# Transformer block with indexed attention, retention, gated projections and RMS norm

A Trainium2 kernel in Tile, and a series of changes to it. Each change is traced through the code, then its result is given.

The kernel streams weight tiles from DRAM, splits each into a high and a low `F32R` part, and multiplies them on the tensor engine, either with three matmuls per tile in `gemms` or with the seven products of `gemm_pair`. Every few matmuls call `step`, which runs delayed work from `soon` (queued by `later`) and then one entry of `todo`, so vector, scalar and GpSimd work and DMAs are interleaved at fixed step counts. Most 128 by 512 operands share the 70 slots of tag "u", wider ones the 5 slots of tag "b", and PSUM results the 8 banks of tag "p". Intermediate results that do not fit are parked in DRAM tensors such as `rr` and `rq` and loaded back. The tile framework records which tile each instruction reads and writes, adds the semaphore waits, and reuses a slot only after the last recorded access.

## The inputs

The reference program's inputs, by name, type and shape:

~~~text
x: float32 [1, 512, 2048]
p: float32 [1, 1, 512, 256]
positions: int32 [1, 512]
w_in: float32 [1, 2048, 13392]
norm_gain: float32 [1, 2048]
w_a_out: float32 [1, 1024, 2048]
w_b_out: float32 [1, 1024, 2048]
w_o: float32 [1, 2048, 2048]
ret_gn_gain: float32 [1, 1024]
w_ple: float32 [1, 256, 2048]
w_ple_gate: float32 [1, 2048, 2048]
rel_bias: float32 [32, 8]
final_gain: float32 [2048]
~~~

## The kernel

This version passes the check below. Parts that the changes do not touch are left out, as marked.

~~~python
import collections
import contextlib
import heapq
import math
import concourse.bass as bass
import concourse.tile as tile
from concourse import mybir
F32 = mybir.dt.float32
F32R = mybir.dt.float32r
BF = mybir.dt.bfloat16
I32 = mybir.dt.int32
AF = mybir.ActivationFunctionType
OP = mybir.AluOpType
L = 512
D = 2048
KT = D // 128
NH = 8
NT = L // 128
EPS = 1e-6
NEG = -1e30
TOFF = [0, 128, 384, 768]
JOFF = [0, 512, 1024]
IOFF = [0, 0, 256, 640]
TWO_PI_INV = 1.0 / (2.0 * math.pi)
ROUND = 12582912.0
PI_A, PI_B = 6.25, 0.03125
PI_C = 0.00193500518798828125
PI_D = 2.0 * math.pi - PI_A - PI_B - PI_C
PI_CLAMP = 3.1415925
def block_kernel(tc, xT, pT, posb, posq, w_in, w_v, w_ik, w_a, w_b, w_o, w_ple, w_gate,
# ... lines 31 to 33 left out
    with contextlib.ExitStack() as ctx:
        cp = ctx.enter_context(tc.tile_pool(name="consts", bufs=1))
        up = ctx.enter_context(tc.tile_pool(name="slots", bufs=U_BUFS))
        bp = ctx.enter_context(tc.tile_pool(name="big", bufs=BIG_BUFS))
        wp = ctx.enter_context(tc.tile_pool(name="weights", bufs=W_BUFS))
        sm = ctx.enter_context(tc.tile_pool(name="small", bufs=8))
        pp = ctx.enter_context(tc.tile_pool(name="psum", bufs=8, space=bass.MemoryType.PSUM))
        dp = ctx.enter_context(tc.tile_pool(name="dram", bufs=1, space=bass.MemoryType.DRAM))
        if MANUAL:
            ctx.enter_context(tc.manual_schedule())
        def U(name, dt=F32):
            return up.tile([128, L], dt, name=name, tag="u")
        def B(name, dt=F32):
            return bp.tile([128, 1280], dt, name=name, tag="b")
        def P(name):
            return pp.tile([128, L], F32, name=name, tag="p")
        def S(name, n):
            return sm.tile([128, n], F32, name=name, tag=f"s{n}")
        def tok(t):
            return slice(128 * t, 128 * t + 128)
# ... lines 54 to 60 left out
        def raw(src, k0, nk, cols, plus=None):
            raws.append((src, k0, nk, cols, plus))
            return len(raws) - 1
        def block(src, chunks, cols=128):
            ids, k0 = [], 0
            for nk in chunks:
                ids.append(len(units))
                units.append((raw(src, k0, nk, cols), None, nk, cols))
                k0 += nk
            return ids
# ... lines 71 to 78 left out
        def view(t, nk, cols):
            return t.rearrange("p a c -> p (a c)")[:, 0:nk * cols].rearrange("p (a c) -> p a c", c=cols)
        def add_block(r, b):
            src, k0 = b
            pool.dma_start(out=raw_tiles[r], in_=src[:, k0:k0 + 8, :], accum_op=OP.add)
        def load_to(n):
            need = max((u[0] for u in units[:n]), default=-1) + 1
            while state["raw"] < need:
# ... lines 87 to 90 left out
                else:
                    t = wp.tile([128, 8, 128], F32, name="wraw", tag="wraw", bufs=RAW_BUFS)
# ... lines 93 to 97 left out
        def split_to(n):
            while state["split"] < min(n, len(units)):
# ... lines 100 to 105 left out
                if i in in_raws:
                    t = wp.tile([128, 2, 512], F32R, name="whl", tag="wraw", bufs=RAW_BUFS)
# ... lines 108 to 110 left out
                else:
                    h, l = (view(wp.tile([128, 8, 128], F32R, name=n, tag=n), nk, cols) for n in ("wh", "wl"))
                act.activation(h, raw, AF.Copy)
                def rest(r=r, plus=plus, l=l, raw=raw, h=h):
# ... lines 115 to 117 left out
                    if isinstance(plus, int):
                        dve.tensor_add(raw, raw, view(raw_tiles[plus], nk, cols))
                    elif plus is not None:
                        add_block(r, plus)
                unfinished[r] = rest
                later(1, rest)
                loaded[i] = (h, l)
                state["split"] += 1
        todo = collections.deque()
        bg = collections.deque()
        soon = []
        tick = [0, 0]
        def later(n, f):
            if n <= 0:
                return f()
            tick[1] += 1
            heapq.heappush(soon, (tick[0] + n, tick[1], f))
        def step():
            tick[0] += 1
            while soon and soon[0][0] <= tick[0]:
                heapq.heappop(soon)[2]()
            f = todo.popleft() if todo else None
            if f is not None:
                f()
            elif bg and tick[0] % state["rate"] == 0:
                bg.popleft()()
        def drain():
            while todo or soon:
                step()
        def ksteps(ids):
            return [(i, k) for i in ids for k in range(units[i][2])]
        def gemms(jobs, ahead=None, order=None, each=None):
            pss = [P(j[4]) for j in jobs]
            seqs = [ksteps(j[0]) for j in jobs]
            late = order is not None
            order = order or range(len(seqs[0]))
            for s in order:
                for ps, seq, (_, w, parts, c, _) in zip(pss, seqs, jobs):
                    i, k = seq[s]
                    if k == 0:
                        split_to(i + (ahead or AHEAD) - (late and s > 0))
                        load_to(i + AHEAD + LOADS)
                    h, l = loaded[i]
                    a, b = parts[s][0][:, c], parts[s][1][:, c]
                    o = ps[:w.stop - w.start, c]
                    pe.matmul(o, h[:, k, w], a, start=(s == order[0]), stop=False)
                    pe.matmul(o, h[:, k, w], b, start=False, stop=False)
                    pe.matmul(o, l[:, k, w], a, start=False, stop=(s == order[-1]))
                    step()
                if each is not None:
                    each(s)
            return pss
        ALL = slice(0, L)
        def gemm(ids, parts, name, c=ALL, order=None):
            return gemms([(ids, slice(0, 128), parts, c, name)], order=order)[0]
        LO, HI = slice(0, 256), slice(256, 512)
        PRODUCTS = ("s3", "a11", "a12", "s4", "s2", "a22", "s1")
        def gemm_pair(ids, X, done, late=False, each=None, e_raw=False):
            p, v, q, r = (P("ps_" + n) for n in ("p", "v", "q", "r"))
            E = {}
            def copy(n, src):
                if not e_raw:
                    E[n] = U(n)
                else:
                    j = ("pv", "e1", "e2", "e3").index(n)
                    if j % 2 == 0:
                        E["t", j // 2] = wp.tile([128, 2, 512], F32, name="e", tag="wraw", bufs=RAW_BUFS)
                    E[n] = E["t", j // 2][:, j % 2, :]
                act.activation(E[n], src, AF.Copy)
            def out(f, x, y, i, c):
                t = U("e_t")
                f(t, x, y)
                done(t[:, LO], t[:, HI], i, c)
            def last():
                copy("e3", p)
                out(dve.tensor_sub, p, E["pv"], 1, HI)
                out(dve.tensor_add, r, E["e3"], 1, LO)
            after = {
                0: lambda: copy("pv", v),
                1: lambda: copy("e1", p),
                2: lambda: out(dve.tensor_sub, q, E["e1"], 0, LO),
                4: lambda: copy("e2", p),
                5: lambda: out(dve.tensor_sub, v, E["e2"], 0, HI),
                6: last,
            }
            banks = (v, p, q, r, p, v, p)
            runs = [(n, range(8), True) for n in range(7)]
            if late:
                runs[0:2] = [(n, range(7), False) for n in (0, 1)] + [(n, (7,), True) for n in (0, 1)]
            count = 0
            for n, ks, end in runs:
                i, o = ids[n], banks[n]
                if ks[0] == 0:
                    split_to(i + AHEAD - (late and n == 1))
                    load_to(i + AHEAD + LOADS)
                parts = (1, 0) if n in (4, 6) else (0, 1)
                for part in parts:
                    w, c = loaded[i][part], (ALL, LO)[part]
                    for k in ks:
                        pe.matmul(o[:, c], w[:, k], X[PRODUCTS[n]][k][:, c], start=(n < 4 and part == 0 and k == 0),
                                  stop=(part == parts[1] and k == 7), skip_group_check=True)
                        count += 1
                        if count % 2 == 0:
                            step()
                if end and n in after:
                    after[n]()
                if end and each is not None:
                    each(n)
        def combos(lo, hi, name, keep=None):
            X = {n: [None] * 8 for n in PRODUCTS}
            T = {}
            def parts(n, k, src, sign=1.0):
# ... lines 230 to 235 left out
                to = keep and keep(n, k)
                if to is None:
                    X[n][k] = t
                else:
                    later(6, lambda: sp.dma_start(to, t.bitcast(F32)))
            def sums(k):
                x, y = lo(k), hi(k)
                t1, t2 = T[k] = U("t1"), U("t2")
                dve.tensor_sub(t2[:, LO], x[:, LO], x[:, HI])
                dve.tensor_sub(t1[:, LO], x[:, HI], y[:, HI])
                dve.tensor_sub(t1[:, HI], x[:, LO], t1[:, LO])
                dve.tensor_sub(t2[:, HI], y[:, LO], t1[:, HI])
# ... lines 248 to 261 left out
        X_STEPS = 4
        K8 = (8, 8)
        col = lambda g, m: w_in[g + m]
        AQ, AK, AZ, IQ, RQ, RK, RZ, GA, GB = 0, 8, 16, 24, 32, 40, 48, 56, 72
# ... lines 266 to 269 left out
        for h in range(NH):
            u_r.append(block_pair(col(RQ, h), col(RK, h)))
            for n in (2 * h, 2 * h + 1):
                g, m = ((GB, 2 * n), (GA, 2 * n - 16))[n >= 8]
                u_g.append(block_pair(col(g, m), col(g, m + 1)))
        u_rz = [block_pair(col(RZ, m), col(RZ, m + 1)) for m in range(0, NH, 2)]
        u_qk = [block_pair(col(AQ, h), col(AK, h)) for h in range(NH)]
        u_az = [block_pair(col(AZ, h), col(AZ, h + 1)) for h in range(0, NH, 2)]
        u_wb = [block(w_b[m], (8,)) for m in range(16)]
        PAIRED = [m + 8 * i for m in range(8) for i in range(2)]
        u_wa = {m: block(w_a[m], (8,)) for m in PAIRED}
        u_d = [block_pair(w_o[m], w_o[m + 8]) for m in range(8)]
        u_p = [block(w_ple[:, 8 * q:8 * q + 8], (8,)) for q in range(MF // 4)]
        u_e = [block_pair(w_gate[m], w_gate[m + 1]) for m in range(0, MF, 2)]
        u_t = block(w_gt[0], (2,) * 3 + (1,) * 10, 512), block(w_pt[0], (1, 1), 512)
        in_raws.update(u_t[0][3:3 + IN_RAWS])
        g_sb = cp.tile([128, 40], F32, name="g_sb")
        sp.dma_start(g_sb, gains)
        ng, fg, gn = g_sb[:, 0:16], g_sb[:, 16:32], g_sb[:, 32:40]
        xs = []
        for k in range(KT):
            if k in (1, 2, 4, 8, 12):
                load_to(state["raw"] + 1)
            if k < 10:
                t = U("xk")
                sp.dma_start(t, xT[:, k, :])
                xs.append(t)
            elif k % 2 == 0:
                t = B("xk2")
                sp.dma_start(t[:, 0:1024].rearrange("p (a c) -> p a c", a=2), xT[:, k:k + 2, :])
                xs += [t[:, 0:512], t[:, 512:1024]]
        cs = cp.tile([128, 130], F32, name="cs")
        ident, invf, halfpi = cs[:, 0:128], cs[:, 128:129], cs[:, 129:130]
        pos_i = U("pos_i", I32)
        posq_i = cp.tile([128, 128], I32, name="posq_i")
        tb = cp.tile([128, 65], F32, name="tb")
        ones = cp.tile([128, 16], F32, name="ones")
        dve.memset(ones, 1.0)
        mhalf = cp.tile([128, 16], F32, name="mhalf")
        dve.memset(mhalf, -0.5)
        hparts = []
        acc = [None, None]
        acc_b = [None]
        def rms_acc(src, k, c=ALL):
            i = k % 2
            if acc[i] is None:
                if i == 0 or acc_b[0] is None:
                    acc_b[0] = B("acc")
                acc[i] = acc_b[0][:, L * i:L * i + L]
                act.activation(acc[i][:, c], src, AF.Square)
            else:
                sq = U("sq")
                act.activation(sq[:, c], src, AF.Square)
                (pool, dve)[i].tensor_add(acc[i][:, c], acc[i][:, c], sq[:, c])
        warm = U("warm", BF)
        dve.memset(warm, 0.0)
        wact = cp.tile([128, 16], F32, name="wact")
        act.activation(wact, mhalf, AF.Copy)
        ps_w = P("ps_warm")
        for i in range(WARM):
            pe.matmul(ps_w, warm[:, 0:128], warm, start=(i == 0), stop=(i == WARM - 1))
        def x_split(k):
            h = U("hh", F32R)
            l = U("hl", F32R)
            act.activation(h, xs[k], AF.Copy, scale=ng[:, k:k + 1])
            dve.scalar_tensor_tensor(l, xs[k], ng[:, k:k + 1], h.bitcast(F32), op0=OP.mult, op1=OP.subtract)
            hparts.append((h, l))
        def rstd_nat(name, ts=range(NT)):
            ps = P("ps_ms")
            for t in ts:
                pe.matmul(ps[:, t:t + 1], acc[0][:, tok(t)], ones[:, 0:1], start=True, stop=True)
            r = cp.tile([128, NT], F32, name=name)
            c = slice(ts[0], ts[-1] + 1)
            dve.tensor_scalar(r[:, c], ps[:, c], 1.0 / D, EPS, op0=OP.mult, op1=OP.add)
            pool.tensor_tensor(r[:, c], r[:, c], mhalf[:, c], op=OP.pow)
            return r
        def bcast(r, name, ts=range(NT)):
            ps = P("ps_bc")
            for t in ts:
                pe.matmul(ps[:, tok(t)], r[:, t:t + 1].to_broadcast([128, 128]), ident, start=True, stop=True)
            o = U(name)
            c = slice(128 * ts[0], 128 * ts[-1] + 128)
# ... lines 352 to 363 left out
        for k in range(2, KT):
            todo.append(lambda k=k: x_split(k))
            if k in (4, 5):
                todo.append(None)
            if k == 11:
                todo.extend([None] * 5)
        for k in range(KT):
            todo.extend([lambda k=k: rms_acc(xs[k], k), None])
        ps_ikw, ps_iq0 = gemms([(u_ik, slice(0, 80), hparts, ALL, "ps_ikw"),
                                (u_ik, slice(80, 208), hparts, slice(128, L), "ps_iq")], 2)
# ... lines 374 to 381 left out
        R = {}
# ... lines 383 to 385 left out
        def f_sum():
            dve.tensor_add(acc[0], acc[0], acc[1])
        def f_rnat():
            R["nat"] = rstd_nat("r_nat")
            acc[0] = acc[1] = None
            r2w = cp.tile([128, NT], F32, name="r2w")
            dve.tensor_mul(r2w, R["nat"], R["nat"])
            dve.tensor_scalar(r2w, r2w, 2.0 ** -5, None, op0=OP.mult)
            R["r2w"] = r2w
        wq = cp.tile([128, NT, 16], F32, name="wq")
        def f_keys1():
# ... lines 397 to 410 left out
            dve.tensor_scalar(krs, kmv.rearrange("p (t c) -> p t c", c=2)[:, :, 1], EPS, None, op0=OP.add)
            pool.tensor_tensor(krs, krs, mhalf[:, 0:NT], op=OP.pow)
            R["k"] = kn, kmv, krs
        def f_keys2():
# ... lines 415 to 432 left out
        thr = cp.tile([128, 128], F32, name="thr")
        d3 = cp.tile([128, 3, 32], BF, name="d3")
        def f_bcast():
            R["b"] = bcast(R["nat"], "r_b")[0]
        def f_pos():
            rel_i = U("rel_i", I32)
            pool.tensor_tensor(rel_i, pos_i, pos_i[:, 0:1].to_broadcast([128, L]), op=OP.subtract)
            dve.tensor_copy(relf, rel_i)
            pool.tensor_tensor(posq_i, posq_i, pos_i[:, 0:1].to_broadcast([128, 128]), op=OP.subtract)
            dve.tensor_copy(thr, posq_i)
            dve.tensor_scalar(thr, thr, tb[:, 64:65], None, op0=OP.add)
            dl = cp.tile([128, 32], F32, name="dl")
# ... lines 445 to 457 left out
        def f_turns(i):
            ang = R["ang"]
            for c in (PI_A, PI_B, PI_C, PI_D)[2 * i:2 * i + 2]:
                dve.scalar_tensor_tensor(ang, R["kk"], -c, ang, op0=OP.mult, op1=OP.add)
            if i:
                dve.tensor_scalar(ang, ang, PI_CLAMP, -PI_CLAMP, op0=OP.min, op1=OP.max)
        def f_rope2():
            ang = R["ang"]
            st = U("st")
            act.activation(st, ang, AF.Sin)
            dve.scalar_tensor_tensor(ang, ang, -1.0, ang, op0=OP.mult, op1=OP.max)
            ct = U("ct")
            act.activation(ct, ang, AF.Sin, scale=-1.0, bias=halfpi)
            dve.tensor_scalar(st[0:64, :], st[0:64, :], -1.0, None, op0=OP.mult)
            R["ct"], R["st"] = ct, st
        N3 = [None] * 3
        todo.extend(N3 * 3 + [f_sum] + N3 * 3 + [f_rnat] + N3 * 3 + [f_bcast, None, f_keys1] + N3 * 3 + [f_keys2] + N3 * 2 + [f_keys3] + N3 * 2)
        later(80, f_pos)
        later(96, f_rope1)
# ... lines 477 to 479 left out
        def index_score(n, lhsT, t):
# ... lines 481 to 483 left out
            q = lhsT[:, tok(t)]
            pe.matmul(ps[:, :ln], q, ikh[:, :ln], start=True, stop=False)
            pe.matmul(ps[:, :ln], q, ikl[:, :ln], start=False, stop=True)
            rl = U("relu")
            act.activation(rl[:, :ln], ps[:, :ln], AF.Relu)
            if n == 0 and t == 1:
                R["isc"] = B("isc")
            a = R["isc"][:, IOFF[t]:IOFF[t] + ln]
            if n == 0:
                dve.tensor_scalar(a, rl[:, :ln], wq[:, t, n:n + 1], None, op0=OP.mult)
            else:
                dve.scalar_tensor_tensor(a, rl[:, :ln], wq[:, t, n:n + 1], a, op0=OP.mult, op1=OP.add)
        def index_tile(m, ix):
            todo.extend(N3)
            for s in range(2):
                for t in range(1, NT):
                    todo.append(lambda s=s, t=t: index_score(2 * m + s, ix[s], t))
        index_tile(0, ix)
        for m in range(1, 8):
            ix = iq_split(gemm(u_iq[m], hparts, "ps_iq", slice(128, L)))
            index_tile(m, ix)
        def f_masks():
            R["mneg"] = bp.tile([128, 2560], BF, name="mneg", tag="b")
# ... lines 507 to 511 left out
            dve.memset(mneg[0:64, 64:128], NEG)
        todo.append(f_masks)
        state["rate"] = BG_RATES[0]
        def topk_round(t, last):
# ... lines 516 to 522 left out
        scr = dp.tile([NH, 128, 1280], F32, name="scr")
        mnd = dp.tile([128, 1280], F32, name="mnd")
        def mask_store():
            t = B("mf")
            dve.tensor_copy(t, R["mneg"][:, 0:1280])
            later(20, lambda: sp.dma_start(mnd, t))
        bias_e = {}
        def bias_mask(b, i):
            t, gs = b
            ln = 128 * (t + 1)
            if i == 0:
                bias_e[b] = bp.tile([128, 2560], BF, name="mk", tag="b")
            q = 4 * gs[i // 4] + i % 4
            dve.tensor_scalar(bias_e[b][:, ln * i:ln * i + ln], relf[:, :ln], thr[:, q:q + 1], None, op0=OP.is_ge)
# ... lines 537 to 557 left out
        def bias_banks(banks):
            for b, ps in [(b, bias_mm(b)) for b in banks]:
                bias_out(b, ps)
        hd = dp.tile([56, 128, L], F32, name="hd")
        x_at = {(n, k): hd[8 * i + k] for i, n in enumerate(PRODUCTS) for k in range(8)}
        xn = {}
        def xn_load(k):
            for i in (k, k + 8):
                xn[i] = U("xn")
                sp.dma_start(xn[i], xT[:, i, :])
        def xn_norm(k):
            for i in (k, k + 8):
                dve.scalar_tensor_tensor(xn[i], xn[i], ng[:, i:i + 1], R["b"], op0=OP.mult, op1=OP.mult)
# ... lines 571 to 582 left out
        for n in range(0, len(banks), 2):
            two = banks[n:n + 2]
            bg.extend([lambda b=b, i=i: bias_mask(b, i) for b in two for i in range(4 * len(b[1]))])
            bg.append(lambda two=two: later(6, lambda: bias_banks(two)))
        def split(src, name, lag=0):
            h = U(name + "h", F32R)
            l = U(name + "l", F32R)
            later(lag, lambda: act.activation(h, src, AF.Copy))
            later(lag and lag + 1, lambda: dve.tensor_sub(l, src, h.bitcast(F32)))
            return h, l
        def three(o, lhs, rhs, cl, cr):
            pe.matmul(o, lhs[0][:, cl], rhs[0][:, cr], start=True, stop=False)
            pe.matmul(o, lhs[0][:, cl], rhs[1][:, cr], start=False, stop=False)
            pe.matmul(o, lhs[1][:, cl], rhs[0][:, cr], start=False, stop=True)
# ... lines 597 to 612 left out
        def normal(ps, name, t, dt=F32):
            v = U(name, dt)
            act.activation(v, ps, AF.Copy, scale=R["nat"][:, t:t + 1])
            return v
        yd, bd, zd, qd, kd = (dp.tile([NH, 128, L], F32, name=n) for n in ("yd", "bd", "zd", "qd", "kd"))
        vd = dp.tile([2, 7, 128, L], F32, name="vd")
        rd = dp.tile([2, NT, 128, L], F32, name="rd")
        def retention(h):
# ... lines 621 to 626 left out
            E = {}
# ... lines 628 to 638 left out
            def queries():
                E["qt"] = U("qt")
                dve.tensor_mul(E["qt"][:, 0:384].rearrange("p (t q) -> p t q", t=3),
                               E[0][:, 128:].rearrange("p (t q) -> p t q", t=3),
                               dect[:, None, 128:256].to_broadcast([128, 3, 128]))
            def scores():
                ps = E["ps"] = P("ps_rs")
                for t in range(NT):
                    pe.matmul(ps[:, tok(t)], E[1][:, tok(t)], E[0][:, tok(t)], start=True, stop=True)
            def decay():
                at = E["at"] = U("at")
                dve.tensor_mul(at.rearrange("p (t q) -> p t q", t=NT), E["ps"].rearrange("p (t q) -> p t q", t=NT),
                               dect[:, None, 0:128].to_broadcast([128, NT, 128]))
            def turn(src, n):
                ps = P("ps_t")
                for t in range(n):
                    pe.transpose(ps[:, tok(t)], src[:, tok(t)], ident)
                return ps[:, 0:128 * n]
            def keys(i):
                if i == 0:
                    E["pk"] = turn(E[1], 3)
                else:
                    E["kn"] = U("kn")
                    act.activation(E["kn"][:, 0:384], E["pk"], AF.Copy, scale=dect[:, 256:257])
# ... lines 663 to 693 left out
            def scale():
                mv, rs = E["mv"], E["rs"]
                yn = U("yn")
                for t in range(NT):
                    dve.tensor_scalar(yn[:, tok(t)], E["py"][:, tok(t)], mv[:, 2 * t:2 * t + 1], rs[:, t:t + 1],
                                      op0=OP.subtract, op1=OP.mult)
                E["yn"] = yn
# ... lines 701 to 714 left out
        def x_load(count):
            while x_wanted and count:
                n, k = x_wanted.popleft()
                Xh[n][k] = U("h" + n, F32R)
                sp.dma_start(Xh[n][k].bitcast(F32), x_at[n, k])
                count -= 1
# ... lines 721 to 738 left out
        sgb, sga, mbs = (dp.tile([16, 128, L], F32, name=n) for n in ("sgb", "sga", "mbs"))
        def gate_pair(ids, finish):
            t = B("go")
            outs = [t[:, 0:512], t[:, 512:1024]]
            have = [0, 0]
            def done(c0, c1, i, q):
                o = outs[i]
                dve.tensor_add(o[:, q], c0, c1)
                have[i] += 1
                if have[i] == 2:
                    later(1, lambda: finish(i, o))
            gemm_pair(ids, Xh, done)
        def to(dst, func):
            def finish(i, o):
                act.activation(o, o, func)
                act.dma_start(dst[i], o)
            return finish
# ... lines 756 to 761 left out
        for n, u in enumerate(u_rz):
            y = B("y2")
            def b_out(i, o, y=y, n=n):
                act.activation(o, o, AF.Silu)
                pool.tensor_mul(o, o, y[:, L * i:L * i + L])
                pool.dma_start(out=bd[2 * n + i], in_=o)
            def y_load(y=y, n=n):
                for i in range(2):
                    sp.dma_start(y[:, L * i:L * i + L], yd[2 * n + i])
# ... lines 771 to 773 left out
            def qk_out(i, o, h=h):
                if i == 0:
                    act.activation(o, o, AF.Copy, scale=128.0 ** -0.5)
                act.dma_start((qd, kd)[i][h], o)
# ... lines 778 to 780 left out
        def attention_head(h):
            hc = slice(128 * (h % 4), 128 * (h % 4) + 128)
            E = {}
            mx = S("mx", 4)
            sums = S("sums", 4)
            def loads():
                for n, d in (("aq", qd), ("ak", kd)):
                    E[n] = U(n)
                    sp.dma_start(E[n], d[h])
                E["bm"] = B("bm")
                sp.dma_start(E["bm"], scr[h])
            def mask():
                pool.dma_start(out=E["bm"], in_=mnd, accum_op=OP.add)
            def values_load():
                if h % 4 == 0:
                    av[:] = [U("av", F32R) for _ in range(6)] + [U("av3")]
                    for i, t in enumerate(av):
                        sp.dma_start(t.bitcast(F32) if i < 6 else t, vd[h // 4, i])
                E["v"] = av[0:6:2], av[1:6:2], av[6]
            def parts(n):
                E[n + "s"] = split(E[n], n)
            def logits(t):
                ln = 128 * (t + 1)
# ... lines 804 to 806 left out
                else:
                    pe.matmul(ps[:, :ln], E["aq"][:, tok(t)], E["ak"][:, 0:ln], start=True, stop=True)
                lg = E["bm"][:, TOFF[t]:TOFF[t] + ln]
                dve.tensor_tensor_reduce(out=lg, in0=ps[:, :ln], in1=lg, scale=1.0, scalar=-3e38,
                                         op0=OP.add, op1=OP.max, accum_out=mx[:, t:t + 1])
            def exps():
                nm = S("nm", 4)
                dve.tensor_scalar(nm, mx, -1.0, None, op0=OP.mult)
                for t in range(NT):
                    lg = E["bm"][:, TOFF[t]:TOFF[t] + 128 * (t + 1)]
                    act.activation(lg, lg, AF.Exp, bias=nm[:, t:t + 1], accum_out=sums[:, t:t + 1])
            def normalize():
                ri = S("ri", 4)
                dve.reciprocal(ri, sums)
                for t in range(NT):
                    lg = E["bm"][:, TOFF[t]:TOFF[t] + 128 * (t + 1)]
                    act.activation(lg, lg, AF.Copy, scale=ri[:, t:t + 1])
            def turn(i):
                ps = E["pt", i] = P("ps_pt")
                js = [(0, t) for t in range(4)] if i == 0 else [(1, 1), (1, 2), (1, 3), (3, 3)] if i == 1 \
                    else [(2, 2), (2, 3)]
                for n, (j, t) in enumerate(js):
                    pe.transpose(ps[:, tok(n)], E["bm"][:, TOFF[t] + 128 * j:TOFF[t] + 128 * j + 128], ident)
# ... lines 830 to 837 left out
            def low(i):
                n = (512, 384, 256)[i]
                c = slice(JOFF[i], JOFF[i] + n)
                dve.tensor_sub(E["p"][1][:, c], E["pt", i][:, 0:n], E["p"][0][:, c].bitcast(F32))
            seq = [(0, 0, 0)] + [(a, b, j) for j in range(1, NT - 1) for a, b in ((0, 0), (0, 1), (1, 0))] \
                + [(0, 0, 3), (0, 1, 0), (1, 0, 0)]
            def outs(n):
# ... lines 845 to 847 left out
                for i in range(3 * n, min(3 * n + 3, len(seq))):
                    a, b, j = seq[i]
                    if j == NT - 1:
                        pe.matmul(po[:, 384:], E["v"][2][:, hc], E["p3"][:, 0:128], start=False, stop=False)
                    else:
                        pe.matmul(po[:, 128 * j:], E["v"][a][j][:, hc], E["p"][b][:, JOFF[j]:JOFF[j] + L - 128 * j],
# ... lines 854 to 857 left out
            def gate(i):
# ... lines 859 to 863 left out
                else:
                    aparts.append(split(E["z"], "a"))
            steps = [(-18, loads), (-8, mask), (-5, lambda: parts("aq")), (-4, lambda: parts("ak")), (4, values_load)]
            steps += [(n, lambda t=t: logits(t)) for t, n in enumerate((6, 7, 8, 9))]
# ... lines 868 to 875 left out
        def b_load(h):
            t = U("bk")
            sp.dma_start(t, bd[h])
            later(25, lambda: bparts.append(split(t, "b", 1)))
        for n in range(NH // 2):
            if n == NH // 2 - 1:
# ... lines 882 to 889 left out
        def gate_load(m):
            if m < 16:
                gates.append(U("sg"))
                sp.dma_start(gates[-1], sgb[m])
        gate_load(0)
        gate_load(1)
        for h in range(NH):
            for n, f in heads[h]:
                later(max(n + HEAD * h + 10, 0), f)
        def project_b(m):
            gate_load(m + 2)
            pw = gemm(u_wb[m], bparts, "ps_w")
            s = gates.popleft()
            dve.tensor_mul(s, pw, s)
            later(4, lambda: sp.dma_start(mbs[m], s))
# ... lines 905 to 908 left out
        for m in PAIRED:
# ... lines 910 to 917 left out
            if m >= 8:
                todo.extend([lambda k=m - 8, i=i: x_step(k, i) for i in (1, 0, 2, 3)])
        rt = {}
        rparts = [None] * 16
        pparts = []
        rr = dp.tile([16, 128, L], F32, name="rr")
        rq = dp.tile([7 * R_KEPT, 128, L], F32, name="rq")
        r_at = {(n, k): rq[R_KEPT * i + k] for i, n in enumerate(PRODUCTS) for k in range(R_KEPT)}
        Xr, r_step = combos(lambda k: rt[k], lambda k: rt[k + 8], "r", lambda n, k: r_at.get((n, k)))
        def r_store(m):
            for i in (m, m + 8):
                sp.dma_start(rr[i], rt[i])
        def r_parts(k, gap):
            for i in (1, 0, 2, 3):
                todo.append(lambda i=i: r_step(k, i))
                todo.extend([None] * gap)
        def r_load(n, k):
            Xr[n][k] = U("r" + n, F32R)
            sp.dma_start(Xr[n][k].bitcast(F32), r_at[n, k])
        def r_loads(n):
            for k in range(R_KEPT):
                later((9, 24, 40)[max(n - 4, 0)] + k, lambda k=k: r_load(PRODUCTS[n], k))
        def p_load(k):
            t = U("pk")
            sp.dma_start(t, pT[:, k, :])
            later(18, lambda: pparts.append(split(t, "p", 1)))
        for m in range(8):
            x2 = B("x2")
            xc = x2[:, 0:512], x2[:, 512:1024]
            for i in range(2):
                sp.dma_start(xc[i], xT[:, m + 8 * i, :])
                rt[m + 8 * i] = xc[i]
            def done(c0, c1, i, q, xc=xc, e=pool if m < 7 else dve):
                dve.tensor_add(c0, c0, c1)
                e.tensor_add(xc[i][:, q], xc[i][:, q], c0)
            if m:
                todo.extend([None] * 4)
                if m <= R_KEPT:
                    r_parts(m - 1, 6)
                todo.append(lambda m=m: r_store(m - 1))
            if m == 7:
                for k in range(2):
                    later(26 + k, lambda k=k: p_load(k))
                later(30, lambda: r_parts(6, 2))
            gemm_pair(u_d[m], Xm, done, late=(m == 0), each=r_loads if m == 7 else None)
        todo.extend([None] * 3)
        r_parts(7, 0)
        todo.append(lambda: r_store(7))
        r_parts(5, 0)
        pws = []
        for m in range(MF):
            i = u_p[m // 4][0]
            if m % 4 == 0:
                split_to(i + AHEAD)
                load_to(i + AHEAD + LOADS)
            h, l = loaded[i]
            ps = P("ps_pw")
            for k in range(2):
                a, b = pparts[k]
                w = 2 * (m % 4) + k
                pe.matmul(ps, h[:, w], a, start=(k == 0), stop=False)
                pe.matmul(ps, h[:, w], b, start=False, stop=False)
                pe.matmul(ps, l[:, w], a, start=False, stop=(k == 1))
                step()
            t = U("pw")
            act.activation(t, ps, AF.Copy)
            pws.append(t)
        ys = {}
        A, C3 = slice(0, 384), slice(384, 512)
        ypair = {}
        def finish_y(m, s, r):
            if m < Y_APART:
                y = pws[m]
            else:
                if m % 2 == 0:
                    ypair[m // 2] = B("y2")
                y = ypair[m // 2][:, L * (m % 2):L * (m % 2) + L]
            dve.tensor_mul(y, pws[m], s)
            pool.tensor_add(y, y, r)
            later(4, lambda: rms_acc(y, m))
            later(5, lambda: act.activation(y, y, AF.Copy, scale=fg[:, m:m + 1]))
            ys[m] = y
        def r_again(k, big):
            t = B("rl") if big else None
            src = (t[:, 0:L], t[:, L:2 * L]) if big else (U("rl"), U("rl"))
            for i in range(2):
                sp.dma_start(src[i], rr[k + i])
            return src
        def r_split(m, src):
            rparts[m] = split(src, "r", 1)
        def r_back(m):
            if m < MF:
                src = r_again(m, False)
            else:
                ypair[m // 2] = t = B("y2")
                src = t[:, 0:L], t[:, L:2 * L]
                for i in range(2):
                    sp.dma_start(src[i], rr[m + i])
                ys[m], ys[m + 1] = src
            for i in range(2):
                later(R_BACK + 4 * i, lambda i=i: r_split(m + i, src[i]))
        for n in range(MF // 2):
            t = B("go")
            outs = t[:, 0:512], t[:, 512:1024]
            rl = {}
            have = [0, 0]
            def done(c0, c1, i, q, n=n, outs=outs, rl=rl, have=have):
                o = outs[i]
                dve.tensor_add(o[:, q], c0, c1)
                have[i] += 1
                if have[i] == 2:
                    later(1, lambda: act.activation(o, o, AF.Sigmoid))
                    later(2, lambda: finish_y(2 * n + i, o, rl["r"][i]))
            later(20, lambda n=n, rl=rl: rl.update(r=r_again(2 * n, True)))
            if n == MF // 2 - 1:
                for j in range(8):
                    later(R_BACK_AT[j], lambda j=j: r_back(2 * j))
            gemm_pair(u_e[n], Xr, done, e_raw=True)
        pparts.clear()
        for k in range(2):
            later(12 + k, lambda k=k: p_load(k))
        r3 = cp.tile([128, 3], F32, name="r3")
        def b_sum():
            dve.tensor_add(acc[0], acc[0], acc[1])
        def b_rms():
            ps = P("ps_mb")
            pe.matmul(ps[:, 0:1], acc[0][:, C3], ones[:, 0:1], start=True, stop=True)
            dve.tensor_scalar(r3[:, 2:3], ps[:, 0:1], 1.0 / D, EPS, op0=OP.mult, op1=OP.add)
        def turn_r():
            ps = P("ps_rn")
            for j in range(4):
                pe.transpose(ps[:, tok(j)], ys[MF + j][:, C3], ident)
            act.activation(rn, ps, AF.Copy)
        rn, fgn = U("rn"), U("fgn")
        sp.dma_start(fgn, fgb)
        todo.extend([None] * 24 + [b_sum] + [None] * 5 + [b_rms, None, None, turn_r])
        def wide(ids, parts, pss, ms, natural):
            seq = ksteps(ids)
            for s, (i, k) in enumerate(seq):
# ... lines 1057 to 1063 left out
                for ps, j in zip(pss, ms):
                    if natural:
                        pe.matmul(ps, a, h[:, k], start=first, stop=False)
                        pe.matmul(ps, a, l[:, k], start=False, stop=False)
                        pe.matmul(ps, b, h[:, k], start=False, stop=last)
                    else:
                        pe.matmul(ps[:, A], h[:, k, tok(j)], a, start=first, stop=False)
                        pe.matmul(ps[:, A], h[:, k, tok(j)], b, start=False, stop=False)
                        pe.matmul(ps[:, A], l[:, k, tok(j)], a, start=False, stop=last)
                    step()
        pgs = [P("ps_pg") for _ in range(4)]
        wide(u_t[0], rparts, pgs, range(4), False)
        sg = [U("sg") for _ in range(4)]
        for j in range(4):
            act.activation(sg[j][:, A], pgs[j][:, A], AF.Sigmoid)
        for j in range(4):
            pw = P("ps_pw")
            wide(u_t[1], pparts, [pw], [j], False)
            y = ys[MF + j]
            dve.tensor_mul(sg[j][:, A], pw[:, A], sg[j][:, A])
            (pool if j % 2 else dve).tensor_add(y[:, A], y[:, A], sg[j][:, A])
            act.activation(sg[j][:, A], y[:, A], AF.Square)
        for j in range(4):
            dve.tensor_add(acc[0][:, A], acc[0][:, A], sg[j][:, A])
            y = ys[MF + j]
            act.activation(y[:, A], y[:, A], AF.Copy, scale=fg[:, MF + j:MF + j + 1])
        F = {}
        def a_rms():
            F["ra"] = rstd_nat("ra", range(3))
        def a_bc():
            F["ba"] = bcast(F["ra"], "ba", range(3))
        def a_out(m):
            e, b = (pool, F["ba"][0]) if m in (0, 3, 6, 9, 12) else (dve, F["ba"][1])
            e.tensor_mul(ys[m][:, A], ys[m][:, A], b[:, A])
            if m < Y_APART:
                sp.dma_start(out[:, m, A], ys[m][:, A])
            elif m % 2:
                t = ypair[m // 2][:, 0:2 * L].rearrange("p (a c) -> p a c", a=2)
                o = out[:, m - 1:m + 1, A] if m < MF else out_a[:, m - MF - 1:m - MF + 1, :]
                sp.dma_start(o, t[:, :, A])
        todo.extend([None] * 5 + [a_rms] + [None] * 3 + [a_bc])
        todo.extend([lambda m=m: (a_out(m), a_out(m + 1)) for m in range(0, 16, 2)])
        pg, pw = P("ps_tg"), P("ps_tw")
        wide(u_t[0], rparts, [pg], [0], True)
        s = U("sg")
        act.activation(s, pg, AF.Sigmoid)
        wide(u_t[1], pparts, [pw], [0], True)
        drain()
        sq = U("sq")
        for i in range(2):
            c = slice(256 * i, 256 * i + 256)
            dve.tensor_mul(s[:, c], pw[:, c], s[:, c])
            dve.tensor_add(s[:, c], s[:, c], rn[:, c])
            act.activation(sq[:, c], s[:, c], AF.Square, accum_out=r3[:, i:i + 1])
        e = r3[:, 2:3]
        for k in range(2):
            dve.scalar_tensor_tensor(e, r3[:, k:k + 1], 1.0 / D, e, op0=OP.mult, op1=OP.add)
        rl = cp.tile([128, 1], F32, name="rl")
        pool.tensor_tensor(rl, e, mhalf[:, 0:1], op=OP.pow)
        dve.tensor_mul(s, s, fgn)
        bb = [P("ps_b3") for _ in range(2)]
        for b in bb:
            pe.matmul(b[:, 0:128], rl.to_broadcast([128, 128]), ident, start=True, stop=True)
        act.activation(s, s, AF.Copy, scale=rl)
        sp.dma_start(out_b, s)
        b3 = U("b3")
        act.activation(b3[:, 0:128], bb[0][:, 0:128], AF.Copy)
        for q in range(MF // 4):
            o = U("yo")
            for i in range(4):
                m = 4 * q + i
                if i == 3:
                    pool.tensor_mul(o[:, tok(i)], ys[m][:, C3], b3[:, 0:128])
                else:
                    dve.tensor_mul(o[:, tok(i)], ys[m][:, C3], bb[1][:, 0:128])
            sp.dma_start(out[:, 4 * q:4 * q + 4, C3], o.rearrange("p (a c) -> p a c", a=4))
MF = 12
U_BUFS = 70
BIG_BUFS = 5
W_BUFS = 3
RAW_BUFS = 7
R_KEPT = 5
R_BACK = 16
R_BACK_AT = [9 + 7 * j for j in range(6)] + [62, 66]
Y_APART = 8
IN_RAWS = 2
AHEAD = 3
LOADS = 5
BG_RATE = 4
BG_RATES = (2, 20, 9)
HEAD = 13
WARM = 10
MANUAL = True
THR = [None, -90, -63, -45, -31, -22, -15, -11, -7, -6, -5, -4, -3, -2, -1, 0,
       1, 2, 3, 4, 5, 6, 7, 8, 12, 16, 23, 32, 46, 64, 91]
ROW = [15, 14, 13, 12, 11, 10, 9, 8, 7, 6, 5, 4, 3, 2, 1, 0,
       17, 18, 19, 20, 21, 22, 23, 24, 25, 26, 27, 28, 29, 30, 31]
def _layout(x, p, positions, w_in, norm_gain, w_a_out, w_b_out, w_o, ret_gn_gain,
            w_ple, w_ple_gate, rel_bias, final_gain):
    import numpy as np
    f32 = np.float32
    def tiles(w, c=128):
        k, n = w.shape
        return np.ascontiguousarray(w.reshape(k // 128, 128, n // c, c).transpose(2, 1, 0, 3))
    def chans(v):
        return v.reshape(-1, 128).T
# ... lines 1170 to 1203 left out
    c[:, 128] = np.tile((10000.0 ** (-np.arange(64) / 64.0)).astype(f32), 2)
# ... lines 1205 to 1216 left out
OUTS = {"y": (128, MF, L), "ya": (128, 16 - MF, 384), "yb": (128, 512)}
def _assemble(y, ya, yb):
    import numpy as np
    def rows(t):
        return t.transpose(2, 1, 0).reshape(t.shape[2], -1)
    last = np.concatenate([rows(ya), yb])
    return np.concatenate([rows(y), last], axis=1)[None]
def kernel(**inputs):
# ... lines 1225 to 1227 left out
    arrays = _layout(**inputs)
    nc = bacc.Bacc("TRN2", target_bir_lowering=False, num_devices=1, dynamic_dma_scratch_size=1024)
    args = [nc.dram_tensor(n, a.shape, mybir.dt.from_np(a.dtype), kind="ExternalInput").ap()
            for n, a in arrays.items()]
    for n, shape in OUTS.items():
        args.append(nc.dram_tensor(n, shape, F32, kind="ExternalOutput").ap())
# ... lines 1234 to 1238 left out
~~~

## The check

Each version is built for the chip and then run in the instruction-level simulator with its race detector on. The run must end, and the outputs must be finite and agree with the reference within bounds. A version can fail by a data race (a PSUM bank conflict among them), a semaphore race, a deadlock, NaN or inf, wrong values, a read of memory that it has not written, or a refusal by the build. The simulator fills memory that was never written with NaN and refuses most reads of bytes that still belong to an earlier tile. Tile gives a tile its slot at its first write; tiles of one tag take their slots in the order in which the code first writes them, while other ready work may be reordered; a deadlock over slots is found when the kernel is built.

## Change 1, to the kernel above

~~~diff
--- before.py
+++ after.py
@@ -1033,9 +1033,6 @@
                 for j in range(8):
                     later(R_BACK_AT[j], lambda j=j: r_back(2 * j))
             gemm_pair(u_e[n], Xr, done, e_raw=True)
-        pparts.clear()
-        for k in range(2):
-            later(12 + k, lambda k=k: p_load(k))
         r3 = cp.tile([128, 3], F32, name="r3")
         def b_sum():
             dve.tensor_add(acc[0], acc[0], acc[1])
@@ -1095,7 +1092,7 @@
         def a_out(m):
             e, b = (pool, F["ba"][0]) if m in (0, 3, 6, 9, 12) else (dve, F["ba"][1])
             e.tensor_mul(ys[m][:, A], ys[m][:, A], b[:, A])
-            if m < Y_APART:
+            if m < MF:
                 sp.dma_start(out[:, m, A], ys[m][:, A])
             elif m % 2:
                 t = ypair[m // 2][:, 0:2 * L].rearrange("p (a c) -> p a c", a=2)
~~~

The second `p_load` of both `pT` blocks is removed, so the final `wide` calls read the first `pparts`, and `a_out` stores blocks below `MF` one by one. Two things are to be checked: whether the tiles in `pparts` can hold their "u" slots through the `u_e` loop with every later `U` tile still obtaining one, and whether `ys[8]` to `ys[11]` each reach `out[:, m, A]` once, after scaling.

`pparts` holds two `ph` and two `pl` tiles. The `u_p` loop reads them, and now `wide(u_t[1], pparts, [pw], [j], False)`, behind all six `u_e` pairs, reads them too. `Xr` holds 7 products of 8 blocks, 56 "u" tiles that every `u_e` pair reads, and `pws` holds 12. Together that is 4 + 12 + 56 = 72 against `U_BUFS = 70`.

The `u_p` loop takes 24 steps, so the five "s1" loads, issued 40 to 44 steps after the last `u_d` pair, fall inside the first `u_e` pair. There 4 + 12 + 51 = 67 slots are held. Three loads make 70; the fourth `sp.dma_start(Xr[n][k].bitcast(F32), r_at[n, k])` waits. Product 6 of that pair reads its block, and the Trainium skill, "TensorE: Matmul & The Clock Gate", states that matmuls start and complete in program order. The tensor engine therefore never reaches `wide`, no pair ends, and no holder is released.

In `a_out`, blocks 8 to 11 are each multiplied, then stored once under `m < MF`. The slot circle alone stops the build.

Verdict: it deadlocks.

Result: the version deadlocked.

~~~text
DeadlockException: Deadlock detected!
Tile rs1_15482 (needed by I-15483, InstDMACopy from kernel.py::936) is waiting for a slot of tag 'u' of pool 'slots' (bufs=70); all of that tag's slots are held by ph_15156, ph_15162, pl_15157, pl_15163, pw_15233, pw_15251, pw_15272, pw_15289, pw_15318, pw_15339, pw_15348, pw_15359, pw_15377, pw_15390, pw_15399, pw_15408, ra11_15046, ra11_15053, ra11_15059, ra11_15063, ra11_15067, ra11_15094, ra11_15257, ra11_15312, ra12_15091, ra12_15097, ra12_15102, ra12_15106, ra12_15110, ra12_15120, ra12_15260, ra12_15315, ra22_15129, ra22_15281, ra22_15336, ra22_15357, ra22_15368, ra22_15375, ra22_15383,  [cut]
If the tiles on a line above must be live at the same time, raise bufs= for their tag or give some of them another tag.
  line 1231, in kernel: with tile.TileContext(nc) as tc:
~~~

## Change 2, to the kernel above

~~~diff
--- before.py
+++ after.py
@@ -947,9 +947,9 @@
             for i in range(2):
                 sp.dma_start(xc[i], xT[:, m + 8 * i, :])
                 rt[m + 8 * i] = xc[i]
-            def done(c0, c1, i, q, xc=xc, e=pool if m < 7 else dve):
-                dve.tensor_add(c0, c0, c1)
-                e.tensor_add(xc[i][:, q], xc[i][:, q], c0)
+            def done(c0, c1, i, q, xc=xc):
+                dve.tensor_add(xc[i][:, q], xc[i][:, q], c0)
+                dve.tensor_add(xc[i][:, q], xc[i][:, q], c1)
             if m:
                 todo.extend([None] * 4)
                 if m <= R_KEPT:
@@ -1095,7 +1095,7 @@
         def a_out(m):
             e, b = (pool, F["ba"][0]) if m in (0, 3, 6, 9, 12) else (dve, F["ba"][1])
             e.tensor_mul(ys[m][:, A], ys[m][:, A], b[:, A])
-            if m < Y_APART:
+            if m < MF:
                 sp.dma_start(out[:, m, A], ys[m][:, A])
             elif m % 2:
                 t = ypair[m // 2][:, 0:2 * L].rearrange("p (a c) -> p a c", a=2)
~~~

In the `u_d` loop `done` now adds `c0` and then `c1` into `xc` on the vector engine, and `a_out` stores every block below `MF` separately. Two things are to be checked: whether both additions into `xc[i][:, q]` are complete before `r_step` and `r_store` read `rt`, and whether the separate stores of `ypair` halves write each block of `out[:, m, A]` once with its final values.

`gemm_pair` calls `done` four times, for (0, LO), (0, HI), (1, HI) and (1, LO), so each half of `xc[0]` and of `xc[1]` gets one `c0` and one `c1`. Both additions are vector instructions on the same `xc[i][:, q]`. The Trainium skill, "VectorE: DVE Perf Modes", states that the drain between two vector instructions does not make a same-engine read-after-write safe; both operands lie in tracked tiles, so a semaphore wait is generated. `r_parts(m - 1, 6)` and `r_store(m - 1)` enter `todo` only after pair `m - 1` has returned. Blocks 5, 6 and 7 are queued later still. Each reader of `rt[k]` and `rt[k + 8]` is recorded behind all the additions and waits for them. The sum is only regrouped.

`ys[8]` to `ys[11]` are disjoint 512-column halves of `ypair[4]` and `ypair[5]`. `a_out(m)` multiplies `ys[m][:, A]` and then, for each of the 12 values below `MF`, issues one store that reads those same columns. Blocks 13 and 15 still store pairs, into `out_a` rows 0:2 and 2:4. The `fg` scaling queued by `finish_y` is recorded at most 7 steps after the last `u_e` pair, before `a_out` enters `todo`. Each block of `out[:, m, A]` is written once, after its multiply.

Verdict: it passes the check.

Result: the version passed the check.

## Change 3, on top of change 2

~~~diff
--- before.py
+++ after.py
@@ -309,17 +309,13 @@
         dve.memset(mhalf, -0.5)
         hparts = []
         acc = [None, None]
-        acc_b = [None]
         def rms_acc(src, k, c=ALL):
+            sq = U("sq")
+            act.activation(sq[:, c], src, AF.Square)
             i = k % 2
             if acc[i] is None:
-                if i == 0 or acc_b[0] is None:
-                    acc_b[0] = B("acc")
-                acc[i] = acc_b[0][:, L * i:L * i + L]
-                act.activation(acc[i][:, c], src, AF.Square)
+                acc[i] = sq
             else:
-                sq = U("sq")
-                act.activation(sq[:, c], src, AF.Square)
                 (pool, dve)[i].tensor_add(acc[i][:, c], acc[i][:, c], sq[:, c])
         warm = U("warm", BF)
         dve.memset(warm, 0.0)
@@ -936,11 +932,11 @@
             sp.dma_start(Xr[n][k].bitcast(F32), r_at[n, k])
         def r_loads(n):
             for k in range(R_KEPT):
-                later((9, 24, 40)[max(n - 4, 0)] + k, lambda k=k: r_load(PRODUCTS[n], k))
+                later(9 + k, lambda k=k: r_load(PRODUCTS[n], k))
         def p_load(k):
             t = U("pk")
             sp.dma_start(t, pT[:, k, :])
-            later(18, lambda: pparts.append(split(t, "p", 1)))
+            todo.append(lambda t=t: pparts.append(split(t, "p", 1)))
         for m in range(8):
             x2 = B("x2")
             xc = x2[:, 0:512], x2[:, 512:1024]
@@ -956,8 +952,8 @@
                     r_parts(m - 1, 6)
                 todo.append(lambda m=m: r_store(m - 1))
             if m == 7:
-                for k in range(2):
-                    later(26 + k, lambda k=k: p_load(k))
+                later(26, lambda: p_load(0))
+                later(28, lambda: p_load(1))
                 later(30, lambda: r_parts(6, 2))
             gemm_pair(u_d[m], Xm, done, late=(m == 0), each=r_loads if m == 7 else None)
         todo.extend([None] * 3)
@@ -982,38 +978,32 @@
             t = U("pw")
             act.activation(t, ps, AF.Copy)
             pws.append(t)
-        ys = {}
+        ys = []
         A, C3 = slice(0, 384), slice(384, 512)
         ypair = {}
         def finish_y(m, s, r):
-            if m < Y_APART:
-                y = pws[m]
-            else:
-                if m % 2 == 0:
-                    ypair[m // 2] = B("y2")
-                y = ypair[m // 2][:, L * (m % 2):L * (m % 2) + L]
-            dve.tensor_mul(y, pws[m], s)
+            y = pws[m]
+            dve.tensor_mul(y, y, s)
             pool.tensor_add(y, y, r)
             later(4, lambda: rms_acc(y, m))
             later(5, lambda: act.activation(y, y, AF.Copy, scale=fg[:, m:m + 1]))
-            ys[m] = y
-        def r_again(k, big):
-            t = B("rl") if big else None
-            src = (t[:, 0:L], t[:, L:2 * L]) if big else (U("rl"), U("rl"))
+            ys.append(y)
+        def r_again(k):
+            t = B("rl")
             for i in range(2):
-                sp.dma_start(src[i], rr[k + i])
-            return src
+                sp.dma_start(t[:, L * i:L * i + L], rr[k + i])
+            return t[:, 0:L], t[:, L:2 * L]
         def r_split(m, src):
             rparts[m] = split(src, "r", 1)
         def r_back(m):
             if m < MF:
-                src = r_again(m, False)
+                src = r_again(m)
             else:
                 ypair[m // 2] = t = B("y2")
                 src = t[:, 0:L], t[:, L:2 * L]
                 for i in range(2):
                     sp.dma_start(src[i], rr[m + i])
-                ys[m], ys[m + 1] = src
+                ys.extend(src)
             for i in range(2):
                 later(R_BACK + 4 * i, lambda i=i: r_split(m + i, src[i]))
         for n in range(MF // 2):
@@ -1028,14 +1018,11 @@
                 if have[i] == 2:
                     later(1, lambda: act.activation(o, o, AF.Sigmoid))
                     later(2, lambda: finish_y(2 * n + i, o, rl["r"][i]))
-            later(20, lambda n=n, rl=rl: rl.update(r=r_again(2 * n, True)))
+            later(20, lambda n=n, rl=rl: rl.update(r=r_again(2 * n)))
             if n == MF // 2 - 1:
                 for j in range(8):
                     later(R_BACK_AT[j], lambda j=j: r_back(2 * j))
             gemm_pair(u_e[n], Xr, done, e_raw=True)
-        pparts.clear()
-        for k in range(2):
-            later(12 + k, lambda k=k: p_load(k))
         r3 = cp.tile([128, 3], F32, name="r3")
         def b_sum():
             dve.tensor_add(acc[0], acc[0], acc[1])
@@ -1099,8 +1086,7 @@
                 sp.dma_start(out[:, m, A], ys[m][:, A])
             elif m % 2:
                 t = ypair[m // 2][:, 0:2 * L].rearrange("p (a c) -> p a c", a=2)
-                o = out[:, m - 1:m + 1, A] if m < MF else out_a[:, m - MF - 1:m - MF + 1, :]
-                sp.dma_start(o, t[:, :, A])
+                sp.dma_start(out_a[:, m - MF - 1:m - MF + 1, :], t[:, :, A])
         todo.extend([None] * 5 + [a_rms] + [None] * 3 + [a_bc])
         todo.extend([lambda m=m: (a_out(m), a_out(m + 1)) for m in range(0, 16, 2)])
         pg, pw = P("ps_tg"), P("ps_tw")
@@ -1144,8 +1130,7 @@
 RAW_BUFS = 7
 R_KEPT = 5
 R_BACK = 16
-R_BACK_AT = [9 + 7 * j for j in range(6)] + [62, 66]
-Y_APART = 8
+R_BACK_AT = [2 + 7 * j for j in range(8)]
 IN_RAWS = 2
 AHEAD = 3
 LOADS = 5
~~~

`rms_acc` accumulates in "u" tiles, `ys` becomes a list, `finish_y` writes into `pws`, `r_again` always uses "b" tiles, `r_loads` and `r_back` are retimed, `p_load` splits through `todo`, and the second `p_load` pass goes. Two things are to be checked: whether `ys[m]` is block `m` wherever it is indexed, and whether every "u" and "b" tile gets a slot without a cycle of waits.

`ys` now takes blocks in call order. In the last `u_e` pair it already has ten entries when `r_back(12)` runs at step 2 + 42 = 44 and extends it with blocks 12 and 13. `finish_y(10)` follows at step 48 + 2 = 50, `r_back(14)` at 51, `finish_y(11)` at 58. Indices 10 to 15 therefore hold blocks 12, 13, 10, 14, 15, 11. That is a fault of values, visible only in a run; the slots are settled earlier, when the kernel is built.

The `u_p` loop takes two steps per `m`. The "s1" loads now come at its steps 9 to 13, and the 12 `todo` entries ending in `r_parts(5, 0)` are gone after step 12. All 56 `Xr` tiles thus precede the eleventh `pw`. With two `ph`, two `pl` and ten `pw` that is 56 + 4 + 10 = 70 slots, so `act.activation(t, ps, AF.Copy)` for `m = 10` waits.

`pparts` is read again by `wide` behind the `u_e` loop, `Xr` by all six pairs, and `pw` by `finish_y`. Every pair needs an "e_t" tile, which stands behind this `pw` in first-write order. No holder can be released.

Verdict: it deadlocks.

Result: the version deadlocked.

~~~text
DeadlockException: Deadlock detected!
Tile pw_15410 (needed by I-15411, InstActivation from kernel.py::979) is waiting for a slot of tag 'u' of pool 'slots' (bufs=70); all of that tag's slots are held by ph_15056, ph_15070, pl_15057, pl_15071, pw_15238, pw_15260, pw_15283, pw_15300, pw_15333, pw_15358, pw_15369, pw_15378, pw_15392, pw_15401, ra11_15047, ra11_15054, ra11_15060, ra11_15067, ra11_15074, ra11_15103, ra11_15268, ra11_15327, ra12_15100, ra12_15106, ra12_15111, ra12_15115, ra12_15119, ra12_15129, ra12_15271, ra12_15330, ra22_15138, ra22_15230, ra22_15236, ra22_15244, ra22_15249, ra22_15266, ra22_15292, ra22_15355, rs1_15 [cut]
If the tiles on a line above must be live at the same time, raise bufs= for their tag or give some of them another tag.
  line 1219, in kernel: with tile.TileContext(nc) as tc:
~~~

## Change 4, on top of change 2

~~~diff
--- before.py
+++ after.py
@@ -940,7 +940,7 @@
         def p_load(k):
             t = U("pk")
             sp.dma_start(t, pT[:, k, :])
-            later(18, lambda: pparts.append(split(t, "p", 1)))
+            todo.append(lambda t=t: pparts.append(split(t, "p", 1)))
         for m in range(8):
             x2 = B("x2")
             xc = x2[:, 0:512], x2[:, 512:1024]
@@ -956,8 +956,8 @@
                     r_parts(m - 1, 6)
                 todo.append(lambda m=m: r_store(m - 1))
             if m == 7:
-                for k in range(2):
-                    later(26 + k, lambda k=k: p_load(k))
+                later(26, lambda: p_load(0))
+                later(28, lambda: p_load(1))
                 later(30, lambda: r_parts(6, 2))
             gemm_pair(u_d[m], Xm, done, late=(m == 0), each=r_loads if m == 7 else None)
         todo.extend([None] * 3)
@@ -1095,7 +1095,7 @@
         def a_out(m):
             e, b = (pool, F["ba"][0]) if m in (0, 3, 6, 9, 12) else (dve, F["ba"][1])
             e.tensor_mul(ys[m][:, A], ys[m][:, A], b[:, A])
-            if m < MF:
+            if m < Y_APART:
                 sp.dma_start(out[:, m, A], ys[m][:, A])
             elif m % 2:
                 t = ypair[m // 2][:, 0:2 * L].rearrange("p (a c) -> p a c", a=2)
~~~

`p_load` queues its split on `todo` instead of `later(18, ...)`, the second early load moves to step 28, and `a_out` again stores blocks from `Y_APART` up in pairs. Two things are to be checked: whether `pparts` holds both splits in order before the `u_p` loop and `wide(u_t[1], ...)` index it, and whether `pk` and its split halves obtain "u" slots in their new write order.

In pair `m = 7`, `todo` receives five entries at the start, so it is empty again by step 26. `step` runs due `later` work before it pops, so `p_load(0)` at step 26 has its split popped in that step, and `p_load(1)` at step 28 likewise. `split` writes its halves one and two steps on, all before the `u_p` loop, which begins after step 56. On the second pass 34 entries are queued ahead, so the loads at steps 12 and 13 get their splits at 35 and 36. `wide(u_t[0], rparts, pgs, range(4), False)` takes 16 × 4 = 64 steps before `pparts` is indexed. Order and contents hold.

By step 30 three `Xm` products are spent: 32 operands remain, ten `Xr` loads are in, and `pk` with its halves adds six, 48 of 70 before `pv`, `e1`, a temporary `e_t` and what `r_parts(6, 2)` adds. After that, each product frees eight operands for five loads. The `u_p` loop peaks at 51 + 4 + 12 = 67, since "s1" loads later. Then the first halves are free, giving 56 + 12 = 68 and two slots for the temporaries `e_t` and `sq`. The second `pk` follows the last `u_e` pair's end, when the 56 are spent.

Verdict: it passes the check.

Result: the version passed the check.

## Change 5, on top of change 2

~~~diff
--- before.py
+++ after.py
@@ -1095,7 +1095,7 @@
         def a_out(m):
             e, b = (pool, F["ba"][0]) if m in (0, 3, 6, 9, 12) else (dve, F["ba"][1])
             e.tensor_mul(ys[m][:, A], ys[m][:, A], b[:, A])
-            if m < MF:
+            if m < Y_APART:
                 sp.dma_start(out[:, m, A], ys[m][:, A])
             elif m % 2:
                 t = ypair[m // 2][:, 0:2 * L].rearrange("p (a c) -> p a c", a=2)
~~~

The bound in `a_out` returns from `MF` to `Y_APART`, so blocks 8 to 11 are stored two at a time from `ypair`. Two things are to be checked: whether both halves of `ypair[m // 2]` hold their final scaled values when the paired store reads `t[:, :, A]`, and whether the slices of `out` and `out_a` together receive each block exactly once.

`todo` holds `(a_out(m), a_out(m + 1))` for even `m`, so both calls of a pair run in one entry. `a_out(8)` multiplies `ys[8][:, A]`, columns 0:384 of `ypair[4]`, on the vector engine and stores nothing, because 8 is neither below `Y_APART` nor odd. `a_out(9)` multiplies `ys[9][:, A]`, columns 512:896, on GpSimd and then stores. The `fg` scaling in `finish_y` was recorded before either. The DMA reads `t[:, :, A]` of the tile that both multiplies wrote, so it waits for both engines, and later code only reads `C3` of these blocks. Both halves are final.

For `m` from 0 to 7 there are eight single stores. Odd `m` of 9 and 11 write `out[:, 8:10, A]` and `out[:, 10:12, A]`. Odd `m` of 13 and 15 write `out_a` rows 0:2 and 2:4, from `ypair[6]` and `ypair[7]`, which `r_back` filled. That is 8 + 4 blocks of `out` and 4 of `out_a`, each once. The closing loop writes only the `C3` columns of `out`, in three stores of four blocks.

Verdict: it passes the check.

Result: the version passed the check.
